# A change to a kernel

A Trainium2 kernel in raw Bass. Each change is traced through the code before it is run; then its result is given, and at the end why.

## The inputs

From the reference program:

~~~python
D_MODEL = 2048
BATCH = 1
SEQ = 256
DEPTH = 1
CHUNK = 64
EPS = 1e-6
POOL_WIDTH = 1024
POOL_WINDOWS = (2, 4, 8, 16)
N_POOL_GROUPS = 4
POOL_GROUP = POOL_WIDTH // N_POOL_GROUPS
N_Q_HEADS = 16
N_KV_HEADS = 4
HEAD_DIM = 64
ATTN_WIDTH = N_Q_HEADS * HEAD_DIM
KV_WIDTH = N_KV_HEADS * HEAD_DIM
WINDOW = 128
WINDOW_CHUNKS = WINDOW // CHUNK
CONV_WIDTH = 1024
CONV_KERNEL = 31
N_BRANCHES = 3
IN_SPLITS = (POOL_WIDTH, POOL_WIDTH, ATTN_WIDTH, KV_WIDTH, KV_WIDTH, ATTN_WIDTH,
             CONV_WIDTH, CONV_WIDTH, CONV_WIDTH, N_BRANCHES * D_MODEL)
IN_WIDTH = 2 * POOL_WIDTH + 2 * ATTN_WIDTH + 2 * KV_WIDTH + 3 * CONV_WIDTH + N_BRANCHES * D_MODEL
kernel_name = "hybrid_pool_swa_conformer_parallel"
_drawn_inputs = setup_inputs
def setup_inputs(seed: int = 0) -> dict:
    key = jax.random.key(seed)
    ks = jax.random.split(key, 20)
    f32 = jnp.float32
    def nrm(k, shape, scale):
        return jax.random.normal(k, shape, f32) * scale
    L, D = DEPTH, D_MODEL
    return {
        "x": nrm(ks[0], (BATCH, SEQ, D), 1.0),
        "c": nrm(ks[1], (BATCH, D), 1.0),
        "norm_g": 1.0 + nrm(ks[2], (L, D), 0.05),
        "w_ada": nrm(ks[3], (L, D, 3 * D), 0.5 * D ** -0.5),
        "b_ada": nrm(ks[4], (L, 3 * D), 0.01),
        "w_in": nrm(ks[5], (L, D, IN_WIDTH), D ** -0.5),
        "pool_w": nrm(ks[6], (L, N_POOL_GROUPS, POOL_GROUP, POOL_GROUP), POOL_GROUP ** -0.5),
        "pool_scale": 1.0 + nrm(ks[7], (L, POOL_WIDTH), 0.1),
        "attn_sink": nrm(ks[8], (L, N_Q_HEADS), 1.0),
        "conv_dw": nrm(ks[9], (L, CONV_KERNEL, CONV_WIDTH), CONV_KERNEL ** -0.5),
        "conv_dw_b": nrm(ks[10], (L, CONV_WIDTH), 0.01),
        "conv_ln_g": 1.0 + nrm(ks[11], (L, CONV_WIDTH), 0.05),
        "conv_ln_b": nrm(ks[12], (L, CONV_WIDTH), 0.01),
        "conv_pw": nrm(ks[13], (L, CONV_WIDTH, CONV_WIDTH), CONV_WIDTH ** -0.5),
        "w_branch_pool": nrm(ks[14], (L, POOL_WIDTH, D), POOL_WIDTH ** -0.5),
        "w_branch_attn": nrm(ks[15], (L, ATTN_WIDTH, D), ATTN_WIDTH ** -0.5),
        "w_branch_conv": nrm(ks[16], (L, CONV_WIDTH, D), CONV_WIDTH ** -0.5),
        "w_out": nrm(ks[17], (L, D, D), D ** -0.5),
        "final_g": 1.0 + nrm(ks[18], (D,), 0.05),
    }
def setup_inputs(seed=0):
    import zlib
    import numpy as np
    out = dict(_drawn_inputs(seed))
    spreads = {}
    factors = {'norm_g': 6.072,
     'b_ada': 8.0,
     'pool_scale': 5.814,
     'attn_sink': 8.0,
     'conv_dw_b': 64.0,
     'conv_ln_g': 49.522,
     'conv_ln_b': 200.0}
    for name, (base, spread) in spreads.items():
        noise = np.random.default_rng([zlib.crc32(name.encode()), seed]).standard_normal(out[name].shape)
        drawn = base * np.exp(spread * noise) if base else spread * noise
        out[name] = __import__('jax').numpy.asarray(drawn.astype(out[name].dtype))
    for name, factor in factors.items():
        out[name] = (out[name] * factor).astype(out[name].dtype)
    return out
~~~

## The kernel

This version passes the check below. Parts that the changes do not touch are left out, as marked.

~~~python
import concourse.bass as bass
from concourse import mybir
from contextlib import ExitStack
P = 128
D_MODEL, SEQ = 2048, 256
TH = SEQ // P
KT = D_MODEL // P
COLS = 512
PK = 4
RING = 4
EPS = 1e-6
BRANCH = 1024
BT = BRANCH // P
TAPS = 31
HEADS, KV_HEADS, HEAD_DIM = 16, 4, 64
GROUP = HEADS // KV_HEADS
CHUNK = 64
WINDOWS = (2, 4, 8, 16)
PAD = 16
SLOT = TAPS - 1 + SEQ
COL_POOL_U, COL_POOL_Z, COL_Q, COL_KV, COL_ATTN_Z = 0, 1024, 2048, 3072, 3584
COL_CONV_A, COL_CONV_B, COL_CONV_Z, COL_GATES = 4608, 5632, 6656, 7680
MASKED = -1e30
V_NORM_G, V_B_ADA, V_POOL_SCALE, V_DW_B, V_LN_G, V_LN_B, V_ROWS = 0, 16, 64, 72, 80, 88, 96
CHUNKS = [("a0", 4), ("b0", 4), ("a1", 4), ("b1", 4), ("u0", 4), ("u1", 4), ("zp0", 4), ("zp1", 4),
# ... lines 26 to 30 left out
OPEN = ("a0", "b0", "a1", "b1", "u0", "u1", "zp0")
QUARTERS = 4
WIDTH = len(OPEN)
OPENING = WIDTH * QUARTERS
STAY = 2
NUM, CHUNK_OF, END = {}, {}, {}
# ... lines 37 to 46 left out
M_END = _m
LOADS = [(_kind, 0, _i) for _kind in ("scale", "shift") for _i in range(4)]
for _k in range(QUARTERS):
    for _j in range(WIDTH):
        LOADS += [("weights", WIDTH * _k + _j, 0)]
        if _k + 1 < QUARTERS and 2 <= _j < 6:
            LOADS += [("shift", _k + 1, _j - 2), ("scale", _k + 1, _j - 2)]
GATE_AFTER = (112, 113, 115, 116, 118, 119, 121, 122, 124, 125, 127, 128, 130, 131, 133, 134)
for _m in range(OPENING, M_END):
    LOADS += [("weights", _m, 0)]
    if _m in GATE_AFTER:
        LOADS += [("gate", *divmod(GATE_AFTER.index(_m), 4))]
LOAD_OF = {load: g for g, load in enumerate(LOADS)}
RAWS = 6
SLOT_OF, BEFORE = [], []
_last = {_s: -1 for _s in range(RAWS)}
for _g in range(len(LOADS)):
    _s = _g % RAWS if _g <= LOAD_OF["weights", WIDTH * (QUARTERS - 1), 0] else min(range(RING), key=_last.get)
    SLOT_OF.append(_s)
    BEFORE.append(_last[_s])
    _last[_s] = _g
def load_of(m):
    return LOAD_OF["weights", m, 0]
def landed(g):
    return 16 * sum(s == SLOT_OF[g] for s in SLOT_OF[:g + 1])
def shifts(g):
    return sum(load[0] == "shift" for load in LOADS[:g + 1])
def raws(g):
    return g + 1 - shifts(g)
TAPS_AT = {m: 4 for m in range(26, 88)}
QUAD = 32
def program(nc, a, out):
    F32 = mybir.dt.float32
    F32R = mybir.dt.float32r
    ALU = mybir.AluOpType
    ACT = mybir.ActivationFunctionType
    AX = mybir.AxisListType.X
    SHARE = 1280
    base = 16512
    KB = 1024
    def at(name, shape, dt, offset):
        return nc.alloc_sbuf_tensor_at(name, shape, dt, offset=base + offset)
    act_h = at("act_h", [P, KT, SEQ], F32R, 0)
    act_l = at("act_l", [P, KT, SEQ], F32R, 16 * KB)
    wh = at("wh", [P, RING, PK, COLS], F32R, 32 * KB)
    wl = at("wl", [P, RING, PK, COLS], F32R, 64 * KB)
    raw = [at(f"raw{s}", [P, PK, COLS], F32, offset * KB) for s, offset in enumerate((96, 104, 112, 120, 128, 184))]
    square_out = at("square_out", [P, D_MODEL], F32, 144 * KB)
    h_tmp = at("h_tmp", [P, PK, SEQ], F32, 136 * KB)
    x_chan = at("x_chan", [P, KT, SEQ], F32, 144 * KB)
    x_tok = at("x_tok", [P, TH, D_MODEL], F32, 160 * KB)
    ada_sums = at("ada_sums", [P, COLS], F32, 176 * KB)
    shift_rows = at("shift_rows", [P, COLS], F32, 178 * KB)
    c_wide = at("c_wide", [P, KT, QUAD], F32, 180 * KB)
    part = {name: at(f"part_{name}", [P, TH, COLS], F32, offset * KB)
            for name, offset in (("a1", 192), ("b1", 196), ("u0", 160), ("u1", 164), ("zp0", 140))}
# ... lines 103 to 137 left out
    ones = at("ones", [P, P], F32, 200 * KB + 512)
# ... lines 139 to 141 left out
    gate_sums = at("gate_sums", [P, COLS], F32, 201 * KB + 2944)
# ... lines 143 to 146 left out
    c_act = small[:, 0:16]
# ... lines 148 to 152 left out
    mod_shift = small[:, 56:60]
# ... lines 154 to 164 left out
    with ctx:
        def bank(name, shape):
            return ctx.enter_context(nc.psum_tensor(name, shape, F32))
        def sem(name):
            return ctx.enter_context(nc.semaphore(name))
        acc = [bank("acc_even", [P, TH, COLS]), bank("acc_odd", [P, TH, COLS])]
        pa = bank("side_a", [P, 2 * COLS])
        pb = bank("side_b", [P, 2 * COLS])
        pa_tok = pa[:, :].rearrange("p (h c) -> p h c", h=TH)
        pb_tok = pb[:, :].rearrange("p (h c) -> p h c", h=TH)
        x_loaded = [sem("x_low_loaded"), sem("x_high_loaded")]
        vec_loaded, tap_loaded = sem("vec_loaded"), sem("tap_loaded")
        c_loaded, sink_loaded, pool_w_loaded = sem("c_loaded"), sem("sink_loaded"), sem("pool_w_loaded")
        gate_b_loaded, x_res_loaded, final_loaded = sem("gate_b_loaded"), sem("x_res_loaded"), sem("final_loaded")
        stored = sem("stored")
        loaded = [sem(f"loaded_{s}") for s in range(RAWS)]
        high_done = sem("high_done")
        raw_done = sem("raw_done")
        shift_done = sem("shift_done")
        used = sem("used")
        acc_free = [sem("acc_even_free"), sem("acc_odd_free")]
        pool_chain, dve_chain = sem("pool_chain"), sem("dve_chain")
        ident_ready, consts_ready, pads_ready = sem("ident_ready"), sem("consts_ready"), sem("pads_ready")
        counts_ready = sem("counts_ready")
        vec_t, vec_ready, c_ready = sem("vec_transposed"), sem("vec_ready"), sem("c_ready")
        c_spread = sem("c_spread")
        first_loaded, first_high, first_low = sem("first_half_loaded"), sem("first_half_high"), sem("first_half_low")
        part_copied, part_added, part_done = sem("part_copied"), sem("part_added"), sem("part_done")
        part_silu = sem("part_silu")
        var_ready, root_ready = sem("var_ready"), sem("root_ready")
        x_squared, x_scaled = sem("x_squared"), sem("x_scaled")
        x_t, x_copied = sem("x_transposed"), sem("x_copied")
        shift_copied = sem("shift_copied")
        mod_t, mod_ready = sem("mod_transposed"), sem("mod_ready")
        h_full, h_high, h_ready = sem("h_full"), sem("h_high"), sem("h_ready")
        glu_ready, glu_t, glu_copied = sem("glu_ready"), sem("glu_transposed"), sem("glu_copied")
        conv_dve, ln_partial = sem("conv_dve"), sem("ln_partial")
# ... lines 202 to 227 left out
        SOURCE = {"a0": (w_in, COL_CONV_A), "a1": (w_in, COL_CONV_A + COLS), "b0": (w_in, COL_CONV_B),
# ... lines 229 to 241 left out
        def freed(name):
            return acc_free[NUM[name] % 2], NUM[name] // 2 + 1
        def sums_of(name):
            return acc[NUM[name] % 2] if name in NUM else pa_tok
        PARTS = WIDTH - STAY
        part_banks = [pa[:, 0:COLS], pa[:, COLS:2 * COLS], pb[:, COLS:2 * COLS]]
        def part_turn(m, h):
            return 2 * (PARTS * (m // WIDTH) + m % WIDTH - STAY) + h
        def scale_columns(q):
            return pb[:, 1:1 + PK] if q else pb[:, COLS:COLS + PK]
        def x_side(b):
            return acc[b % 2][:, :, :].rearrange("p h (t s) -> p (h t) s", s=SEQ)
        UNITS = 2 * KV_HEADS
        PAIRS = GROUP // 2
        def unit_pair(u):
            return u // 4
        def unit_heads(u):
            for n in range(GROUP):
                j = n // PAIRS
                yield n, j, 2 * unit_pair(u) + j, PAIRS * (u // 2 % 2) + n % PAIRS
        def score_step(u):
            return 71 + 2 * u
        @block.sync
        def _(sp):
            sp.dma_start(c_in, a["c"][0].rearrange("(p k) -> p k", k=KT)).then_inc(c_loaded, 16)
            for g, (kind, q, i) in enumerate(LOADS):
                if g == 1:
                    for h in range(TH):
                        sp.dma_start(x_tok[:, h, :], x_rows[:, h, :]).then_inc(x_loaded[h], 16)
                before = BEFORE[g]
                if before >= 0 and LOADS[before][0] == "shift":
                    sp.wait_ge(shift_done, shifts(before))
                elif before >= 0:
                    sp.wait_ge(raw_done, raws(before))
                if kind == "weights":
                    name, piece, _ = CHUNK_OF[q]
                    w, col = SOURCE[name]
                    k0 = PK * piece
                else:
                    w, k0 = w_ada, PK * i
                    col = COLS * q + {"shift": 0, "scale": D_MODEL, "gate": 2 * D_MODEL}[kind]
                first = 0
                if g == load_of(0):
                    first = PK // 2
                    sp.dma_start(raw[SLOT_OF[g]][:, 0:first, :], w[:, k0:k0 + first, col:col + COLS]
                                 ).then_inc(first_loaded, 16)
                sp.dma_start(raw[SLOT_OF[g]][:, first:PK, :], w[:, k0 + first:k0 + PK, col:col + COLS]
                             ).then_inc(loaded[SLOT_OF[g]], 16)
            for h in range(TH):
                sp.wait_ge(out_ready, h + 1)
                sp.dma_start(out_rows[:, h, 0:SHARE], x_res[:, h, 0:SHARE]).then_inc(stored, 16)
            sp.wait_ge(stored, 16 * 2 * TH)
        @block.gpsimd
        def _(pool):
            count = [0]
            def chained(ins):
                count[0] += 1
                ins.then_inc(pool_chain, 1)
                pool.wait_ge(pool_chain, count[0])
            chained(nc.gpsimd.memset(ident[:, :], 0.0))
            nc.gpsimd.affine_select(out=ident[:, :], in_=ident[:, :], compare_op=ALU.not_equal, fill=1.0,
                                    base=0, pattern=[[-1, P]], channel_multiplier=1).then_inc(ident_ready, 1)
            for row, name, rows in ((V_NORM_G, "norm_g", 16), (V_B_ADA, "b_ada", 48),
                                    (V_POOL_SCALE, "pool_scale", 8), (V_DW_B, "conv_dw_b", 8),
                                    (V_LN_G, "conv_ln_g", 8), (V_LN_B, "conv_ln_b", 8)):
                pool.dma_start(vec_rows[row:row + rows, :], a[name][0].rearrange("(r p) -> r p", p=P)
                               ).then_inc(vec_loaded, 16)
            tap_view = a["conv_dw"][0].rearrange("k (t c) -> (k t) c", c=P)
            for i in range(2):
                pool.dma_start(tap_rows[0:124, i, :], tap_view[124 * i:124 * (i + 1), :]).then_inc(tap_loaded, 16)
            pool.dma_start(sinks, a["attn_sink"][0, :].partition_broadcast(P)).then_inc(sink_loaded, 16)
            nc.gpsimd.iota(inv_count[:, 3, :], pattern=[[1, PAD]], base=1, channel_multiplier=0,
                           allow_small_or_imprecise_dtypes=True).then_inc(counts_ready, 1)
            nc.gpsimd.memset(ones[:, :], 1.0)
            chained(nc.gpsimd.memset(mask[:, :], 0.0))
            nc.gpsimd.memset(mask[0:CHUNK, CHUNK:P], MASKED)
            nc.gpsimd.memset(mask[0:CHUNK, P + 3 * CHUNK:P + 4 * CHUNK], MASKED)
            nc.gpsimd.memset(mask[CHUNK:P, P:P + CHUNK], MASKED).then_inc(consts_ready, 1)
            pool.wait_ge(h_ready, KT)
            pool.dma_start(pool_w[:, :, :, :], a["pool_w"][0].rearrange("g (k p) n -> p g k n", p=P)
                           ).then_inc(pool_w_loaded, 16)
            nc.gpsimd.memset(conv_slots[:, 2:BT + 2, 0:TAPS - 1], 0.0)
            nc.gpsimd.memset(pool_in[:, :, 0:PAD], 0.0).then_inc(pads_ready, 1)
            pool.wait_ge(used, END["pw1"])
            pool.dma_start(x_res[:, :, :], x_rows).then_inc(x_res_loaded, 16)
            pool.dma_start(final_rows[:, :], a["final_g"].partition_broadcast(P)).then_inc(final_loaded, 16)
            pool.wait_ge(y_t, 6)
            pool.dma_start(gate_rows[:, :], a["b_ada"][0, 2 * D_MODEL:3 * D_MODEL].partition_broadcast(P)
                           ).then_inc(gate_b_loaded, 16)
        @block.scalar
        def _(act):
            def split(m):
                if m < M_END:
                    g = load_of(m)
                    act.wait_ge(loaded[SLOT_OF[g]], landed(g))
                    if m >= RING:
                        act.wait_ge(used, m - RING + 1)
                    nc.scalar.activation(wh[:, m % RING], raw[SLOT_OF[g]][:, :, :], ACT.Copy).then_inc(high_done, 1)
            def evacuate(name, dst, func):
                act.wait_ge(used, END[name])
                nc.scalar.activation(dst, sums_of(name)[:, :, :], func).then_inc(acc_free[NUM[name] % 2], 1)
            def spread(dst, src, ready, count, signal):
                act.wait_ge(ready, count)
                nc.scalar.activation(dst, src, ACT.Copy).then_inc(signal, 1)
            def by_tiles(bank_):
                return bank_[:, :].rearrange("p (t s) -> p t s", t=4)
            act.wait_ge(c_loaded, 16)
            nc.scalar.activation(c_act, c_in, ACT.Silu).then_inc(c_ready, 1)
            for h in range(TH):
                act.wait_ge(x_loaded[h], 16)
                if h:
                    act.wait_ge(x_squared, h)
                nc.scalar.activation(square_out[:, :], x_tok[:, h, :], ACT.Square,
                                     accum_out=x_sum[:, h:h + 1]).then_inc(x_squared, 1)
            act.wait_ge(var_ready, 1)
            nc.scalar.activation(x_rstd, x_var, ACT.Sqrt).then_inc(root_ready, 1)
            for b in range(4):
                spread(x_chan[:, 4 * b:4 * b + 4, :], x_side(b), x_t, b + 1, x_copied)
            def copy_shift(q):
                spread(shift_rows[:, :], pb[:, 0:COLS], shift_done, 4 * (q + 1), shift_copied)
            def first_split(half):
                g = load_of(0)
                tiles = slice(PK // 2 * half, PK // 2 * (half + 1))
                if half:
                    act.wait_ge(loaded[SLOT_OF[g]], landed(g))
                else:
                    act.wait_ge(first_loaded, 16)
                nc.scalar.activation(wh[:, 0, tiles, :], raw[SLOT_OF[g]][:, tiles, :], ACT.Copy
                                     ).then_inc(high_done if half else first_high, 1)
            def modulate_tile(t):
                act.wait_ge(mod_ready, 1)
                nc.scalar.activation(act_h[:, t, :], x_chan[:, t, :], ACT.Identity, scale=mod_scale[:, t:t + 1],
                                     bias=mod_shift[:, t:t + 1]).then_inc(h_high, 1)
            def modulate(q):
                act.wait_ge(mod_ready, q + 1)
                act.wait_ge(h_ready, PK * q)
                for t in range(PK):
                    last = nc.scalar.activation(h_tmp[:, t, :], x_chan[:, PK * q + t, :], ACT.Identity,
                                                scale=mod_scale[:, t:t + 1], bias=mod_shift[:, t:t + 1])
                last.then_inc(h_full, 1)
                act.wait_ge(h_full, q)
                nc.scalar.activation(act_h[:, PK * q:PK * q + PK, :], h_tmp[:, :, :], ACT.Copy).then_inc(h_high, PK)
            def keep(m):
                act.wait_ge(used, m + 1)
                for h in range(TH):
                    nc.scalar.activation(part[CHUNK_OF[m][0]][:, h, :], part_banks[part_turn(m, h) % 3], ACT.Copy
                                         ).then_inc(part_copied, 1)
# ... lines 389 to 415 left out
            def softmax_exp(u):
                width = P * (u % 2 + 1)
                act.wait_ge(max_ready, u + 1)
                for g in range(GROUP):
                    cols = slice(g * width, (g + 1) * width)
                    nc.scalar.activation(probs[:, cols], probs[:, cols], ACT.Exp, bias=neg_max[:, g:g + 1],
                                         accum_out=denom[:, g:g + 1])
                nc.scalar.activation(sink_exp, sink_exp, ACT.Exp).then_inc(exp_done, 1)
            def copy_probs(u):
                width = COLS * (u % 2 + 1)
                act.wait_ge(probs_td, u + 1)
                nc.scalar.activation(probs_t[:, :, :].rearrange("p k c -> p (k c)")[:, 0:width],
                                     pb[:, 0:width], ACT.Copy).then_inc(probs_copied, 1)
            def take_q(i):
                name = f"q{i}"
                act.wait_ge(used, END[name])
                for h in range(TH):
                    last = nc.scalar.activation(
                        q_tok[:, h, :].rearrange("p (g k d) -> p k g d", k=2, g=GROUP),
                        sums_of(name)[:, h, :].rearrange("p (k g d) -> p k g d", k=2, g=GROUP), ACT.Copy)
                last.then_inc(acc_free[NUM[name] % 2], 1)
            def gate_sigmoid(name, buffer, merges):
                if merges:
                    act.wait_ge(merged_ready, merges)
                evacuate(name, gate_sig[buffer][:, :, :], ACT.Sigmoid)
            def square_result(j, h, ready):
                act.wait_ge(res_ready, ready)
                if j or h:
                    act.wait_ge(res_squared, TH * j + h)
                nc.scalar.activation(square_dump, x_res[:, h, bass.ts(j, COLS)], ACT.Square,
                                     accum_out=out_sums[:, 4 * h + j:4 * h + j + 1]).then_inc(res_squared, 1)
            for m in range(OPENING - WIDTH - RING + 1, M_END):
# ... lines 448 to 465 left out
                if m in (35, 37):
                    b = (m - 35) // 2
                    act.wait_ge(y_t, 1 + b)
                    for t in range(4):
                        k = 4 * b + t
                        last = nc.scalar.activation(y_h[:, k, :], (pb, pa)[b][:, bass.ts(t, SEQ)], ACT.Copy,
                                                    scale=vec[:, V_POOL_SCALE + k:V_POOL_SCALE + k + 1])
                    last.then_inc(y_high, 1)
                if m == 59:
                    evacuate("za0", zs_attn[:, :, 0:COLS], ACT.Silu)
# ... lines 476 to 518 left out
                if m == 99:
                    act.wait_ge(ln_scaled, 1)
                    for t in range(BT):
                        last = nc.scalar.activation(conv_slots[:, t, 0:SEQ], conv_slots[:, t, 0:SEQ], ACT.Silu,
                                                    scale=vec[:, V_LN_G + t:V_LN_G + t + 1],
                                                    bias=vec[:, V_LN_B + t:V_LN_B + t + 1])
                    last.then_inc(ln_silu, 1)
                if m == 100:
                    act.wait_ge(ln_silu, 1)
# ... lines 528 to 550 left out
        def _(dve):
            count = [0]
            def chained(ins):
                count[0] += 1
                ins.then_inc(dve_chain, 1)
                dve.wait_ge(dve_chain, count[0])
            def split(m):
                if m < M_END:
                    dve.wait_ge(high_done, m + 1)
                    nc.vector.tensor_tensor(wl[:, m % RING], raw[SLOT_OF[load_of(m)]][:, :, :],
                                            wh[:, m % RING].bitcast(F32), ALU.subtract).then_inc(raw_done, 1)
            def low_halves(number, dst_h, dst_l, src):
                dve.wait_ge(y_high, number)
                nc.vector.tensor_tensor(dst_l, src[:, :].rearrange("p (t s) -> p t s", t=4),
                                        dst_h.bitcast(F32), ALU.subtract).then_inc(y_ready, 1)
            def inverse_root(root, var, tmp, number):
                dve.wait_ge(root_ready, number)
                chained(nc.vector.reciprocal(root, root))
                chained(nc.vector.scalar_tensor_tensor(tmp, root, -0.5, root, ALU.mult, ALU.mult))
                chained(nc.vector.tensor_tensor(tmp, tmp, var, ALU.mult))
                chained(nc.vector.scalar_tensor_tensor(root, tmp, 1.5, root, ALU.add, ALU.mult))
            def vectors():
                dve.wait_ge(vec_t, 1)
                nc.vector.tensor_copy(vec[:, :], pa[:, 0:V_ROWS])
                nc.vector.tensor_copy(taps[:, :].rearrange("p (i r) -> p i r", i=2),
                                      pa[:, 128:640].rearrange("p (i r) -> p i r", i=2)[:, :, 0:124]
                                      ).then_inc(vec_ready, 1)
                dve.wait_ge(vec_ready, 1)
                scale_b = vec[:, V_B_ADA + KT:V_B_ADA + 2 * KT]
                chained(nc.vector.tensor_scalar(scale_b, scale_b, 1.0, None, ALU.add))
            def scale_piece(q, i):
                g = LOAD_OF["scale", q, i]
                if q and i == 0:
                    dve.wait_ge(mod_t, q)
                dve.wait_ge(loaded[SLOT_OF[g]], landed(g))
                if i:
                    dve.wait_ge(raw_done, raws(LOAD_OF["scale", q, i - 1]))
                for t in range(PK):
                    src, column = raw[SLOT_OF[g]][:, t, :], c_act[:, PK * i + t:PK * i + t + 1]
                    if i == 0 and t == 0:
                        last = nc.vector.tensor_scalar(ada_sums[:, :], src, column, None, ALU.mult)
                    else:
                        last = nc.vector.scalar_tensor_tensor(ada_sums[:, :], src, column, ada_sums[:, :],
                                                              ALU.mult, ALU.add)
                    if t < PK - 1:
                        chained(last)
                last.then_inc(raw_done, 1)
            def first_split_rest():
                tiles = slice(PK // 2, PK)
                dve.wait_ge(high_done, 1)
                nc.vector.tensor_tensor(wl[:, 0, tiles, :], raw[SLOT_OF[load_of(0)]][:, tiles, :],
                                        wh[:, 0, tiles, :].bitcast(F32), ALU.subtract).then_inc(raw_done, 1)
            def first_split_tile(t):
                dve.wait_ge(first_high, 1)
                nc.vector.tensor_tensor(wl[:, 0, t, :], raw[SLOT_OF[load_of(0)]][:, t, :], wh[:, 0, t, :].bitcast(F32),
                                        ALU.subtract).then_inc(first_low, 1)
            def modulation_columns(q):
                k = PK * q
                dve.wait_ge(mod_t, q + 1)
                if q:
                    dve.wait_ge(h_high, PK * q)
                chained(nc.vector.tensor_tensor(mod_scale, scale_columns(q), vec[:, V_B_ADA + KT + k:V_B_ADA + KT + k + 4],
                                                ALU.add))
                nc.vector.tensor_tensor(mod_scale, mod_scale, vec[:, V_NORM_G + k:V_NORM_G + k + 4], ALU.mult)
                groups = pb[:, 0:COLS].rearrange("p (t g r) -> p t g r", t=PK, g=PK)[:, :, :, 0]
                chained(nc.vector.tensor_reduce(mod_shift, groups, AX, ALU.add))
                nc.vector.tensor_tensor(mod_shift, mod_shift, vec[:, V_B_ADA + k:V_B_ADA + k + 4], ALU.add
                                        ).then_inc(mod_ready, 1)
            def hidden_tile(t):
                dve.wait_ge(mod_ready, 1)
                chained(nc.vector.tensor_scalar(h_tmp[:, t, :], x_chan[:, t, :], mod_scale[:, t:t + 1],
                                                mod_shift[:, t:t + 1], ALU.mult, ALU.add))
                dve.wait_ge(h_high, t + 1)
                nc.vector.tensor_tensor(act_l[:, t, :], h_tmp[:, t, :], act_h[:, t, :].bitcast(F32), ALU.subtract
                                        ).then_inc(h_ready, 1)
            def hidden_low(q):
                dve.wait_ge(h_high, PK * (q + 1))
                nc.vector.tensor_tensor(act_l[:, PK * q:PK * q + PK, :], h_tmp[:, :, :],
                                        act_h[:, PK * q:PK * q + PK, :].bitcast(F32), ALU.subtract).then_inc(h_ready, PK)
            def add_part(m):
                total = part[CHUNK_OF[m][0]]
                dve.wait_ge(used, m + 1)
                dve.wait_ge(part_copied, 2 * PARTS)
                for h in range(TH):
                    nc.vector.tensor_tensor(total[:, h, :], part_banks[part_turn(m, h) % 3], total[:, h, :], ALU.add
                                            ).then_inc(part_added, 1)
            def last_part(name):
                total = part[name][:, :, :]
                dve.wait_ge(used, END[name])
                dve.wait_ge(part_added, 4 * PARTS)
                ins = nc.vector.tensor_tensor(total, sums_of(name)[:, :, :], total, ALU.add)
                if name in NUM:
                    ins.then_inc(acc_free[NUM[name] % 2], 1)
                    dve.wait_ge(*freed(name))
                    nc.vector.engine_nop().then_inc(part_done, 1)
                else:
                    ins.then_inc(part_done, 1)
            dve.wait_ge(c_ready, 1)
            nc.vector.tensor_copy(c_wide[:, :, :], c_act.unsqueeze(2).broadcast_to([P, KT, QUAD])).then_inc(c_spread, 1)
            scale_piece(0, 0)
            dve.wait_ge(x_squared, 2)
            nc.vector.tensor_scalar(x_var, x_sum, 1.0 / D_MODEL, EPS, ALU.mult, ALU.add).then_inc(var_ready, 1)
            dve.wait_ge(var_ready, 1)
            inverse_root(x_rstd, x_var, newton, 1)
            for h in range(TH):
                last = nc.vector.tensor_scalar(x_tok[:, h, :], x_tok[:, h, :], x_rstd[:, h:h + 1], None, ALU.mult)
            last.then_inc(x_scaled, 1)
            scale_piece(0, 1)
            scale_piece(0, 2)
# ... lines 660 to 716 left out
            def pool_windows(i):
                dve.wait_ge(u_copied, i + 1)
                for g in (2 * i, 2 * i + 1):
# ... lines 720 to 735 left out
                    if g == 2 * i:
                        chained(last)
                last.then_inc(mixed_ready, 1)
            def pool_gated(i):
                half = zs_pool[:, :, bass.ts(i, COLS)]
                dve.wait_ge(pool_mm, i + 1)
                if i:
                    dve.wait_ge(*freed("zp1"))
                else:
                    dve.wait_ge(part_silu, 2)
                nc.vector.tensor_tensor(half, (pb_tok, pa_tok)[i], pool_silu[i][:, :, :], ALU.mult
                                        ).then_inc(pool_z_used, 1)
            def score_max(u):
# ... lines 749 to 759 left out
                else:
                    dve.wait_ge(sink_loaded, 16)
                    dve.wait_ge(consts_ready, 1)
                nc.vector.scalar_tensor_tensor(masked, scores, HEAD_DIM ** -0.5,
                                               shown.unsqueeze(1).broadcast_to([P, GROUP, width]),
                                               ALU.mult, ALU.add).then_inc(scores_read, 1)
                dve.wait_ge(scores_read, u + 1)
                chained(nc.vector.tensor_reduce(row_max, masked, AX, ALU.max))
# ... lines 768 to 770 left out
            def denominators(u):
                dve.wait_ge(exp_done, u + 1)
                chained(nc.vector.tensor_tensor(denom, denom, sink_exp, ALU.add))
                nc.vector.reciprocal(inv_den, denom).then_inc(denom_ready, 1)
            def attend(u):
                h = u % 2
                dve.wait_ge(pv_done, u + 1)
                dve.wait_ge(denom_ready, u + 1)
                dve.wait_ge(*freed(f"za{unit_pair(u)}"))
                for n, _, hkv, g in unit_heads(u):
                    z = zs_attn[:, h, bass.ts(hkv * GROUP + g, HEAD_DIM)]
                    last = nc.vector.scalar_tensor_tensor(z, pb[:, bass.ts(n, HEAD_DIM)], inv_den[:, n:n + 1], z,
                                                          ALU.mult, ALU.mult)
                last.then_inc(attn_ready, 1)
            def merge(branch, j):
                name = "b" + branch + str(j)
# ... lines 787 to 795 left out
                else:
                    nc.vector.tensor_tensor(gates, sums_of(name)[:, :, :], gates, ALU.mult
                                            ).then_inc(acc_free[NUM[name] % 2], 1)
                    dve.wait_ge(*freed(name))
                    nc.vector.tensor_tensor(total, total, gates, ALU.add).then_inc(merged_ready, 1)
            def gate_piece(q, i):
                g = LOAD_OF["gate", q, i]
                dve.wait_ge(loaded[SLOT_OF[g]], landed(g))
                if q and i == 0:
                    dve.wait_ge(gate_rows_mm, q)
                for t in range(PK):
# ... lines 807 to 809 left out
                    else:
                        if t:
                            dve.wait_ge(gate_summed, 12 * q + 3 * i + t)
                        else:
                            dve.wait_ge(raw_done, raws(LOAD_OF["gate", q, i - 1]))
                        last = nc.vector.scalar_tensor_tensor(gate_sums[:, :], src, column, gate_sums[:, :],
                                                              ALU.mult, ALU.add)
                    last.then_inc(gate_summed if t < PK - 1 else raw_done, 1)
            def residual(j):
                name, cols = f"o{j}", bass.ts(j, COLS)
                dve.wait_ge(used, END[name])
                if j:
                    dve.wait_ge(res_ready, j)
                nc.vector.tensor_tensor(out_tmp[:, :, :], sums_of(name)[:, :, :],
                                        gate_rows[:, cols].unsqueeze(1).broadcast_to([P, TH, COLS]), ALU.mult
                                        ).then_inc(acc_free[NUM[name] % 2], 1)
                dve.wait_ge(*freed(name))
                nc.vector.tensor_tensor(x_res[:, :, cols], x_res[:, :, cols], out_tmp[:, :, :], ALU.add
                                        ).then_inc(res_ready, 1)
            def scale_result(j):
                cols = bass.ts(j, COLS)
                if j == 0:
                    dve.wait_ge(final_loaded, 16)
                dve.wait_ge(res_squared, TH * (j + 1))
                nc.vector.tensor_tensor(x_res[:, :, cols], x_res[:, :, cols],
                                        final_rows[:, cols].unsqueeze(1).broadcast_to([P, TH, COLS]), ALU.mult)
            taps_done = 0
            for m in range(OPENING - WIDTH - RING + 1, M_END):
# ... lines 838 to 853 left out
                if m in (36, 38):
                    b = (m - 36) // 2
                    dve.wait_ge(y_high, 1 + b)
                    for t in range(4):
                        k = 4 * b + t
                        last = nc.vector.scalar_tensor_tensor(y_l[:, k, :], (pb, pa)[b][:, bass.ts(t, SEQ)],
                                                              vec[:, V_POOL_SCALE + k:V_POOL_SCALE + k + 1],
                                                              y_h[:, k, :].bitcast(F32), ALU.mult, ALU.subtract)
                    last.then_inc(y_ready, 1)
                if m in (88, 91):
                    b = (m - 88) // 3
# ... lines 865 to 882 left out
                if m == 98:
                    dve.wait_ge(ln_sq_summed, 1)
                    nc.vector.tensor_scalar(ln_stat[:, :], pa[:, COLS:COLS + SEQ], 1.0 / BRANCH, EPS,
                                            ALU.mult, ALU.add).then_inc(var_ready, 1)
                    dve.wait_ge(var_ready, 2)
                    inverse_root(ln_rstd[:, :], ln_stat[:, :], ln_newton[:, :], 2)
# ... lines 889 to 905 left out
                if m in (116, 122, 128, 134):
# ... lines 907 to 909 left out
                    row = gate_rows[:, bass.ts(q, COLS)]
                    nc.vector.tensor_tensor(row, row, pa[:, 0:COLS], ALU.add).then_inc(gate_added, 1)
                if m in (131, 133, 135, 137):
                    j = (m - 131) // 2
# ... lines 914 to 938 left out
            for h in range(TH):
                rest = x_res[:, h, cols]
                dve.wait_ge(tile_summed, h + 1)
                chained(nc.vector.tensor_tensor(out_tmp[:, h, :], sums_of("o3")[:, h, :], gate_rows[:, cols],
                                                ALU.mult))
                nc.vector.tensor_tensor(rest, rest, out_tmp[:, h, :], ALU.add).then_inc(res_ready, 1)
                dve.wait_ge(res_squared, 3 * TH + h + 1)
                total = out_sum[:, h:h + 1]
                chained(nc.vector.tensor_reduce(total, out_sums[:, 4 * h:4 * h + 4], AX, ALU.add))
                nc.vector.tensor_scalar(total, total, 1.0 / D_MODEL, EPS, ALU.mult, ALU.add).then_inc(var_ready, 1)
                chained(nc.vector.tensor_tensor(rest, rest, final_rows[:, cols], ALU.mult))
                dve.wait_ge(var_ready, 3 + h)
# ... lines 951 to 955 left out
        def _(pe):
            def products(lhs_h, lhs_l, k, slot, i, sums, h, begin, end):
                tokens = slice(P * h, P * (h + 1))
                xh, xl = lhs_h[:, k, tokens], lhs_l[:, k, tokens]
                nc.tensor.matmul(sums, xh, wh[:, slot, i, :], start=begin, stop=False)
                nc.tensor.matmul(sums, xh, wl[:, slot, i, :], start=False, stop=False)
                return nc.tensor.matmul(sums, xl, wh[:, slot, i, :], start=False, stop=end)
            def piece(lhs_h, lhs_l, k0, m, sums, first, last):
                pe.wait_ge(raw_done, raws(load_of(m)))
                for i in range(PK):
                    for h in range(TH):
                        ins = products(lhs_h, lhs_l, k0 + i, m % RING, i, sums[:, h, :], h,
                                       first and i == 0, last and i == PK - 1)
                ins.then_inc(used, 1)
            def first_piece(sums):
                for i in range(PK):
                    pe.wait_ge(h_ready, i + 1)
                    if i < PK // 2:
                        pe.wait_ge(first_low, i + 1)
                    if i == PK // 2:
                        pe.wait_ge(raw_done, raws(load_of(0)))
                    for h in range(TH):
                        ins = products(act_h, act_l, i, 0, i, sums[:, h, :], h, i == 0, False)
                ins.then_inc(used, 1)
            def transpose4(dst, src, ready):
                for t in range(4):
                    for h in range(TH):
                        ins = nc.tensor.transpose(dst[:, SEQ * t + P * h:SEQ * t + P * (h + 1)],
                                                  src(h, t), ident[:, :])
                ins.then_inc(ready, 1)
            def block_of(buf, col=0):
                return lambda h, t: buf[:, h, col + P * t:col + P * (t + 1)]
            def shift_piece(q, i):
                g = LOAD_OF["shift", q, i]
                pe.wait_ge(loaded[SLOT_OF[g]], landed(g))
                if q and i == 0:
                    pe.wait_ge(mod_ready, q)
                for t in range(PK):
                    rows = slice(QUAD * t, QUAD * (t + 1))
                    ins = nc.tensor.matmul(pb[rows, 0:COLS], c_wide[:, PK * i + t, :], raw[SLOT_OF[g]][:, t, :],
                                           start=(i == 0), stop=(i == 3), tile_position=(0, QUAD * t))
                ins.then_inc(shift_done, 1)
            def scale_sums(q):
                pe.wait_ge(raw_done, raws(LOAD_OF["scale", q, 3]))
                pe.wait_ge(consts_ready, 1)
                for t in range(PK):
                    ins = nc.tensor.matmul(scale_columns(q)[:, t:t + 1], ada_sums[:, P * t:P * (t + 1)], ones[:, 0:1],
                                           start=True, stop=True)
                return ins
            def modulation(q):
                pe.wait_ge(shift_copied, q + 1)
                for t in range(PK):
                    ins = nc.tensor.transpose(pb[:, P * t:P * (t + 1)], shift_rows[:, P * t:P * (t + 1)], ident[:, :])
                if q:
                    ins = scale_sums(q)
                ins.then_inc(mod_t, 1)
            def halves(m):
                pe.wait_ge(raw_done, raws(load_of(m)))
                for h in range(TH):
                    turn = part_turn(m, h)
                    if 3 <= turn < 3 + 2 * PARTS:
                        pe.wait_ge(part_copied, turn - 2)
                    elif turn >= 3:
                        pe.wait_ge(part_added, turn - 2 - 2 * PARTS)
                    for i in range(PK):
                        ins = products(act_h, act_l, PK * (m // WIDTH) + i, m % RING, i, part_banks[turn % 3], h,
                                       i == 0, i == PK - 1)
                ins.then_inc(used, 1)
            def x_transposes(b):
                if b >= 2:
                    pe.wait_ge(x_copied, b - 1)
                dst = x_side(b)
                for t in range(4):
                    for h in range(TH):
                        ins = nc.tensor.transpose(dst[:, t, P * h:P * (h + 1)],
                                                  x_tok[:, h, COLS * b + P * t:COLS * b + P * (t + 1)], ident[:, :])
                ins.then_inc(x_t, 1)
# ... lines 1033 to 1042 left out
            pe.wait_ge(tap_loaded, 16 * 2)
            nc.tensor.transpose(pa[:, 0:V_ROWS], vec_rows[0:V_ROWS, :], ident[0:V_ROWS, 0:V_ROWS])
            nc.tensor.transpose(pa[:, 128:252], tap_rows[0:124, 0, :], ident[0:124, 0:124])
            nc.tensor.transpose(pa[:, 384:508], tap_rows[0:124, 1, :], ident[0:124, 0:124]).then_inc(vec_t, 1)
            shift_piece(0, 2)
            scale_sums(0)
            shift_piece(0, 3)
            modulation(0)
            pe.wait_ge(x_copied, 4)
            pe.wait_ge(vec_ready, 1)
            for k in range(QUARTERS - 1):
                if k:
                    pe.wait_ge(h_ready, PK * (k + 1))
                for j in range(WIDTH):
                    m = WIDTH * k + j
                    if m == 0:
                        first_piece(sums_of(OPEN[0]))
                    elif j < STAY:
                        piece(act_h, act_l, PK * k, m, sums_of(OPEN[j]), k == 0, False)
                    else:
                        halves(m)
                    if 1 <= j < 5:
                        shift_piece(k + 1, j - 1)
                    if j == 5:
                        modulation(k + 1)
            pe.wait_ge(h_ready, KT)
            def pool_mix(i):
                pe.wait_ge(mixed_ready, i + 1)
                pe.wait_ge(pool_w_loaded, 16)
                pe.wait_ge(u_copied, i + 1)
                dst = (pb, pa)[i]
                for h in range(TH):
                    for gg in range(2):
                        g = 2 * i + gg
                        for k in range(2):
                            lo = PAD + P * h
                            ins = nc.tensor.matmul(dst[:, COLS * h + SEQ * gg:COLS * h + SEQ * (gg + 1)],
                                                   pool_in[:, 2 * g + k, lo:lo + P], pool_w[:, g, k, :],
                                                   start=(k == 0), stop=(k == 1))
                ins.then_inc(pool_mm, 1)
            def unit_scores(u):
                h = u % 2
                width = P * (h + 1)
                if u:
                    pe.wait_ge(scores_read, u)
                pe.wait_ge(q_copied, 1 + min(u, 1))
                pe.wait_ge(k_copied, 1)
                for n, j, hkv, g in sorted(unit_heads(u), key=lambda head: (head[3], head[1])):
                    rows = slice(HEAD_DIM * j, HEAD_DIM * (j + 1))
                    ins = nc.tensor.matmul(pa[:, SEQ * n:SEQ * n + width], q_chan[rows, unit_pair(u), g, P * h:P * (h + 1)],
                                           k_chan[rows, unit_pair(u), 0:width], start=True, stop=True)
                ins.then_inc(scores_done, 1)
            def unit_transpose(u):
                h = u % 2
                width = P * (h + 1)
                pe.wait_ge(exp_done, u + 1)
                if u:
                    pe.wait_ge(attn_ready, u)
                for kt in range(h + 1):
                    for g in range(GROUP):
                        ins = nc.tensor.transpose(pb[:, COLS * kt + P * g:COLS * kt + P * (g + 1)],
                                                  probs[:, g * width + P * kt:g * width + P * (kt + 1)], ident[:, :])
                ins.then_inc(probs_td, 1)
            def unit_values(u):
                h = u % 2
                pe.wait_ge(probs_copied, u + 1)
                for n, _, hkv, _ in unit_heads(u):
                    for kt in range(h + 1):
                        ins = nc.tensor.matmul(pb[:, HEAD_DIM * n:HEAD_DIM * (n + 1)],
                                               probs_t[:, kt, P * n:P * (n + 1)],
                                               kv_tok[:, kt, SEQ + HEAD_DIM * hkv:SEQ + HEAD_DIM * (hkv + 1)],
                                               start=(kt == 0), stop=(kt == h))
                ins.then_inc(pv_done, 1)
            def column_sums(dst, ready):
                nc.tensor.matmul(dst, ones[:, :], ln_stat[:, :], start=True, stop=True).then_inc(ready, 1)
            for m in range(OPENING - WIDTH, M_END - RING):
                name, i, pieces = CHUNK_OF[m]
# ... lines 1120 to 1207 left out
                if m in (114, 120, 126, 132):
                    q = (m - 114) // 6
                    pe.wait_ge(raw_done, raws(LOAD_OF["gate", q, 3]))
                    if q:
                        pe.wait_ge(gate_added, q)
# ... lines 1213 to 1234 left out
_INPUTS = ["x", "c", "norm_g", "w_ada", "b_ada", "w_in", "pool_w", "pool_scale", "attn_sink", "conv_dw",
           "conv_dw_b", "conv_ln_g", "conv_ln_b", "conv_pw", "w_branch_pool", "w_branch_attn",
           "w_branch_conv", "w_out", "final_g"]
def kernel(**inputs):
# ... lines 1239 to 1243 left out
    for name in _INPUTS:
        array = np.ascontiguousarray(inputs[name])
        arrays[f"in_{name}"] = array
        args[name] = nc.dram_tensor(f"in_{name}", array.shape, mybir.dt.from_np(array.dtype),
                                    kind="ExternalInput").ap()
    out = nc.dram_tensor("out", (1, SEQ, D_MODEL), mybir.dt.float32, kind="ExternalOutput").ap()
# ... lines 1250 to 1253 left out
~~~

## The check

Each version is built for the chip and then run in the instruction-level simulator with its race detector on. The run must end, and the outputs must be finite and agree with the reference within bounds. A version can fail by a data race, a semaphore race, a deadlock, NaN or inf, wrong values, a read of memory that it has not written, or a refusal by the build. The simulator fills memory that was never written with NaN and refuses most reads of bytes that still belong to an earlier tile.

## Change 1, to the kernel above

~~~diff
--- before.py
+++ after.py
@@ -71,6 +71,12 @@
     return 16 * sum(s == SLOT_OF[g] for s in SLOT_OF[:g + 1])
 def shifts(g):
     return sum(load[0] == "shift" for load in LOADS[:g + 1])
+def by_pool(load):
+    return load[0] == "shift" and load[1] > 0 and load[2] < 2
+def pool_shifts(g):
+    return sum(by_pool(load) for load in LOADS[:g + 1])
+def pe_shifts(g):
+    return shifts(g) - pool_shifts(g)
 def raws(g):
     return g + 1 - shifts(g)
 TAPS_AT = {m: 4 for m in range(26, 88)}
@@ -180,7 +186,7 @@
         loaded = [sem(f"loaded_{s}") for s in range(RAWS)]
         high_done = sem("high_done")
         raw_done = sem("raw_done")
-        shift_done = sem("shift_done")
+        shift_done, pool_summed = sem("shift_done"), sem("shift_summed_by_pool")
         used = sem("used")
         acc_free = [sem("acc_even_free"), sem("acc_odd_free")]
         pool_chain, dve_chain = sem("pool_chain"), sem("dve_chain")
@@ -269,8 +275,10 @@
                     for h in range(TH):
                         sp.dma_start(x_tok[:, h, :], x_rows[:, h, :]).then_inc(x_loaded[h], 16)
                 before = BEFORE[g]
-                if before >= 0 and LOADS[before][0] == "shift":
-                    sp.wait_ge(shift_done, shifts(before))
+                if before >= 0 and by_pool(LOADS[before]):
+                    sp.wait_ge(pool_summed, pool_shifts(before))
+                elif before >= 0 and LOADS[before][0] == "shift":
+                    sp.wait_ge(shift_done, pe_shifts(before))
                 elif before >= 0:
                     sp.wait_ge(raw_done, raws(before))
                 if kind == "weights":
@@ -317,6 +325,24 @@
             nc.gpsimd.memset(mask[0:CHUNK, CHUNK:P], MASKED)
             nc.gpsimd.memset(mask[0:CHUNK, P + 3 * CHUNK:P + 4 * CHUNK], MASKED)
             nc.gpsimd.memset(mask[CHUNK:P, P:P + CHUNK], MASKED).then_inc(consts_ready, 1)
+            pool.wait_ge(c_ready, 1)
+            for q in range(1, QUARTERS):
+                if q > 1:
+                    pool.wait_ge(mod_t, q)
+                for i in range(2):
+                    g = LOAD_OF["shift", q, i]
+                    pool.wait_ge(loaded[SLOT_OF[g]], landed(g))
+                    for t in range(PK):
+                        src, column = raw[SLOT_OF[g]][:, t, :], c_act[:, PK * i + t:PK * i + t + 1]
+                        dst = src if i or t else gate_sums[:, :]
+                        last = nc.gpsimd.tensor_tensor(dst, src, column.broadcast_to([P, COLS]), ALU.mult)
+                        if i or t:
+                            chained(last)
+                            last = nc.gpsimd.tensor_tensor(gate_sums[:, :], gate_sums[:, :], src, ALU.add)
+                        if t < PK - 1:
+                            chained(last)
+                    last.then_inc(pool_summed, 1)
+                    pool.wait_ge(pool_summed, 2 * q - 1 + i)
             pool.wait_ge(h_ready, KT)
             pool.dma_start(pool_w[:, :, :, :], a["pool_w"][0].rearrange("g (k p) n -> p g k n", p=P)
                            ).then_inc(pool_w_loaded, 16)
@@ -358,7 +384,7 @@
             for b in range(4):
                 spread(x_chan[:, 4 * b:4 * b + 4, :], x_side(b), x_t, b + 1, x_copied)
             def copy_shift(q):
-                spread(shift_rows[:, :], pb[:, 0:COLS], shift_done, 4 * (q + 1), shift_copied)
+                spread(shift_rows[:, :], pb[:, 0:COLS], shift_done, pe_shifts(LOAD_OF["shift", q, 3]), shift_copied)
             def first_split(half):
                 g = load_of(0)
                 tiles = slice(PK // 2 * half, PK // 2 * (half + 1))
@@ -614,6 +640,8 @@
                 nc.vector.tensor_tensor(mod_scale, mod_scale, vec[:, V_NORM_G + k:V_NORM_G + k + 4], ALU.mult)
                 groups = pb[:, 0:COLS].rearrange("p (t g r) -> p t g r", t=PK, g=PK)[:, :, :, 0]
                 chained(nc.vector.tensor_reduce(mod_shift, groups, AX, ALU.add))
+                if q:
+                    chained(nc.vector.tensor_tensor(mod_shift, mod_shift, pb[:, 1 + PK:1 + 2 * PK], ALU.add))
                 nc.vector.tensor_tensor(mod_shift, mod_shift, vec[:, V_B_ADA + k:V_B_ADA + k + 4], ALU.add
                                         ).then_inc(mod_ready, 1)
             def hidden_tile(t):
@@ -988,12 +1016,13 @@
             def shift_piece(q, i):
                 g = LOAD_OF["shift", q, i]
                 pe.wait_ge(loaded[SLOT_OF[g]], landed(g))
-                if q and i == 0:
+                first = 2 if q else 0
+                if q and i == first:
                     pe.wait_ge(mod_ready, q)
                 for t in range(PK):
                     rows = slice(QUAD * t, QUAD * (t + 1))
                     ins = nc.tensor.matmul(pb[rows, 0:COLS], c_wide[:, PK * i + t, :], raw[SLOT_OF[g]][:, t, :],
-                                           start=(i == 0), stop=(i == 3), tile_position=(0, QUAD * t))
+                                           start=(i == first), stop=(i == 3), tile_position=(0, QUAD * t))
                 ins.then_inc(shift_done, 1)
             def scale_sums(q):
                 pe.wait_ge(raw_done, raws(LOAD_OF["scale", q, 3]))
@@ -1007,7 +1036,11 @@
                 for t in range(PK):
                     ins = nc.tensor.transpose(pb[:, P * t:P * (t + 1)], shift_rows[:, P * t:P * (t + 1)], ident[:, :])
                 if q:
-                    ins = scale_sums(q)
+                    scale_sums(q)
+                    pe.wait_ge(pool_summed, pool_shifts(LOAD_OF["shift", q, 3]))
+                    for t in range(PK):
+                        ins = nc.tensor.matmul(pb[:, 1 + PK + t:2 + PK + t], gate_sums[:, P * t:P * (t + 1)], ones[:, 0:1],
+                                               start=True, stop=True)
                 ins.then_inc(mod_t, 1)
             def halves(m):
                 pe.wait_ge(raw_done, raws(load_of(m)))
@@ -1061,7 +1094,7 @@
                         piece(act_h, act_l, PK * k, m, sums_of(OPEN[j]), k == 0, False)
                     else:
                         halves(m)
-                    if 1 <= j < 5:
+                    if 3 <= j < 5:
                         shift_piece(k + 1, j - 1)
                     if j == 5:
                         modulation(k + 1)
~~~

### Trace

1. The diff, hunk by hunk.
- Helpers `by_pool`, `pool_shifts`, `pe_shifts`: shift loads with q > 0 and i < 2 are counted apart.
- New semaphore `pool_summed`.
- SP: the wait before refilling a `raw` slot is split three ways.
- GpSimd: new loop; reads `raw`, `c_act`; writes `raw` in place and `gate_sums`; uses `pool_chain`, `pool_summed`, `mod_t`, `loaded`.
- ACT `copy_shift`: new count on `shift_done`.
- DVE `modulation_columns`: adds `pb[:, 5:9]` into `mod_shift`.
- PE `shift_piece`: the group starts at i = 2 for q > 0.
- PE `modulation`: four matmuls of `gate_sums` with `ones` into `pb[:, 5:9]`.
- PE loop: `shift_piece` only for j = 3, 4.

2. Load order and slots. g0-3 scale 0, g4-7 shift 0. Then g8 w0, g9 w1, g10 w2, g11 shift(1,0), g12 scale(1,0), g13 w3, g14 shift(1,1), g15 scale(1,1), g16 w4, g17 shift(1,2), g18, g19 w5, g20 shift(1,3), g21 scale(1,3), g22 w6, g23 w7. Each of the first three quarters takes 15 loads. Pool loads: g11, 14, 26, 29, 41, 44. Up to w21 at g53 the slot is g % 6, so these use slots 5, 2, 2, 5, 5, 2, and each is followed in its slot by g + 6 (17, 20, 32, 35, 47, 50).

3. Counts on `shift_done`. PE increments 4 times for q = 0 and 2 times for each later q: totals 4, 6, 8, 10. `pe_shifts(LOAD_OF["shift", q, 3])`: g7 gives 4; g20 gives 8 - 2 = 6; g35 gives 12 - 4 = 8; g50 gives 16 - 6 = 10. SP at g23 has before = 17 and waits for 7 - 2 = 5, the increment of `shift_piece(1, 2)`. The numbers agree.

4. Counts on `pool_summed`. `2 * q - 1 + i` gives 1, 2 for q = 1, then 3, 4, then 5, 6. `pool_shifts` at g11, 14, 26, 44 is 1, 2, 3, 6; PE waits for 2, 4, 6. One engine increments, and it waits for each value itself, so each wait names one increment.

5. Ordering inside the GpSimd loop. For i = 0, t = 0 the multiply writes `gate_sums` and is chained because `t < PK - 1`. For t = 1, 2 the multiply is chained, then the add is chained. For t = 3 the multiply is chained and the add carries `pool_summed`, followed by `pool.wait_ge(pool_summed, ...)`. The Trainium skill, GPSIMD Engine Reference, warns that consecutive Pool instructions are no barrier; here every dependent pair has a semaphore between. The neighbours before are memsets of `mask`, other bytes. No instruction carries two increments.

6. Is the in-place write to `raw` ordered against the DMAs? The load in: `pool.wait_ge(loaded[SLOT_OF[g]], landed(g))`. The next load into the slot: `sp.wait_ge(pool_summed, pool_shifts(before))`, met by the t = 3 add, which follows all chained instructions of that piece. Could `landed(g)` be met by the next DMA's increments? That DMA is issued only after the same SP wait, so it cannot. PE no longer reads these loads.

7. `gate_sums`: who writes first, and who else touches it? The i = 0, t = 0 multiply writes all 512 columns before the first add reads them. PE reads after `pe.wait_ge(pool_summed, ...)`. The rewrite for q = 2 waits for `mod_t >= 2`; `modulation(0)` gives 1 and `modulation(1)` gives 2, on its last new matmul. The Trainium skill, TensorE: Matmul & The Clock Gate, states that matmuls end in program order, so all four reads are done. DVE's `gate_piece` first writes after loads beyond w112, and DVE has passed `dve.wait_ge(mod_t, q + 1)` for q = 3 by then, which follows the last PE read and, through `pool_summed`, the last Pool write. The bytes are 201 KB + 2944 onward, 2048 long. The neighbouring allocations in lines 103 to 146 are left out, so an early alias cannot be checked.

8. `c_act`: Silu writes it and increments `c_ready`; `pool.wait_ge(c_ready, 1)` precedes the read. `column.broadcast_to([P, COLS])` steps 0 in the free dimension only, partitions from dim 0. All Pool operands are fp32 SBUF; none is PSUM. `ones` is covered by `pe.wait_ge(consts_ready, 1)` in `scale_sums`.

9. PSUM columns. After the transposes DVE reads `groups`, columns 128t + 32g, so 0, 32, 64 and so on. Scale uses 1 to 4, the new sums 5 to 8: disjoint. `start=True` clears bits, not data, per the Trainium skill, PSUM — Partial Sum Buffer. The next `shift_piece(q, 2)` starts with `start=True` per quadrant and waits on `mod_ready >= q`, which now rides after the new DVE read, itself chained. ACT's read of the bank precedes the transposes by `shift_copied`. DVE reads after `mod_t`. The new add has one PSUM input and sits between two chained points. No bank is shared at once.

10. Values. `c_act[p, k]` multiplies k-tile k exactly as in `scale_piece`: column `PK * i + t` with `raw[:, t, :]` loaded from `k0 = PK * i`. Pool sums tiles 0 to 7 per partition; the matmul with `ones[:, 0:1]` sums partitions, giving channel 128t + p in column 5 + t. PE gives tiles 8 to 15 through `groups`, `mod_shift[p, t]` for the same channel. Both parts are added once.

11. Deadlock, q = 1. Pool needs g11 (before g5, `shift_done` 2) and g14 (before g8, w0 split). g17 needs Pool piece 1, g20 piece 2. PE: m3 (g13), `shift_piece(1, 2)` g17, m4 (g16), `shift_piece(1, 3)` g20, m5 (g19), `modulation(1)`. g20 stands after g19, whose before is g13, raw split of w3, needing `used >= 0`; g18 needs scale(1,0) on DVE. Neither needs a later PE step, going by the printed lines.

12. Deadlock, q = 2. Pool waits for `mod_t >= 2`, then g26 (before g20, `shift_done` 6, met before `modulation(1)`) and g29 (before g23, split of w7, `used >= 4`). `modulation(1)` needs only loads up to g21. g32 and g35 then release. g23 now waits for `shift_piece(1, 2)` after m3, as in the old loop, where j = 3 issued the same piece. The `mod_ready` wait on PE moves later, which relaxes it. q = 3 repeats this at +15. The Pool's later `h_ready >= 16` follows `modulation(3)`, after all Pool pieces. The ACT and DVE schedules that call `split`, `copy_shift` and `scale_piece` are left out.

13. Removed waits. `shift_piece(q, 0)` and `(q, 1)` took two `loaded` waits, now on Pool, and the `mod_ready` wait, now at i = 2. Between lies `halves` on `part_banks`, whose `pb[:, COLS:2 * COLS]` is the other bank; for q = 0 `scale_columns(0)` lies there, but `first_piece` waits on `h_ready`, which follows `mod_ready`.

14. Weighing. No printed line shows a race, miscount or cycle. The riskiest new access is the early write of `gate_sums`, closed against PE by `pool.wait_ge(mod_t, q)`; an unseen alias of its bytes remains possible, and a build objection to the broadcast operand on GpSimd is a smaller risk. The forecast is a pass.

Verdict before the run: it passes the check (chance of passing: 77 in 100).

### Result

The version failed with a data race.

~~~text
RaceCondition: Serialization hazard (Pool instruction with Q7 core 0 writing SBUF partitions 64-79 then Pool instruction with Q7 core 4 writing SBUF partitions 64-79): the earlier instruction is Pool instruction #22 and engine Pool is only synchronized with Pool instructions through #19 when the current instruction issues; two Q7 cores both reading, or both writing, the same 16 SBUF partitions at the same time can corrupt data and hang the Pool engine (seen on trn2 hardware). Make the Pool engine wait for the earlier instruction's completion before it issues the current one.
Earlier instruction:
I-542 :  PL Memset out=[dt.float32@mask_109_set+24704:[[384, 64], [1, 64]]] mode=Const constant=4048155338  update:S[consts_ready]++1
Current instruction:
I-545 :  PL TensorTensor wait:S[loaded_5]>=32 out=[dt.float32@gate_sums_110_set:[[512, 128], [1, 512]]] in=[dt.float32@raw5_58_set:[[2048, 128], [1, 512]], dt.float32@small_112_set:[[128, 128], [0, 512]]] op=AluOpType.mult  update:S[pool_chain]++1
~~~

## Trying a fix

Both instructions are on Pool. The earlier one, #22, is `nc.gpsimd.memset(mask[CHUNK:P, P:P + CHUNK], MASKED)`. Q7 cores are counted from the operand's start partition, here 64, so core 0 writes partitions 64-79. The current one, I-545, is the first multiply into `gate_sums`; it starts at partition 0, so core 4 writes 64-79. Its `loaded_5>=32` is the load of g11, and `c_ready` comes from ACT; neither orders it after #22. The last chained instruction, the whole-`mask` memset, is #19. Step 5 looked only at bytes. The change set this off by putting the loop where `pool.wait_ge(h_ready, KT)` used to follow. #22 already increments `consts_ready`, so Pool has to wait for that before the loop. All other printed Pool compute operands start at partition 0.

~~~diff
--- before.py
+++ after.py
@@ -326,4 +326,5 @@
             nc.gpsimd.memset(mask[0:CHUNK, P + 3 * CHUNK:P + 4 * CHUNK], MASKED)
             nc.gpsimd.memset(mask[CHUNK:P, P:P + CHUNK], MASKED).then_inc(consts_ready, 1)
+            pool.wait_ge(consts_ready, 1)
             pool.wait_ge(c_ready, 1)
             for q in range(1, QUARTERS):
~~~

`consts_ready` is raised once, by #22 itself, so the wait names exactly the completion the message asks for. The two `mask` memsets before it start at partition 0 and keep the same core per partition as the loop. No cycle arises, because nothing ahead of #22 on Pool waits for a later step, and no count changes. What remains is a fault the early stop hid, chiefly an unseen alias of `gate_sums` or a left-out schedule; a pass is likely. Chance of passing: 84 in 100.

The patched version passed the check.

The run confirms the wait on `consts_ready` and the loop behind it; the patched version was not run on a chip. The patch cures the fault by adding the missing completion order and keeps the whole change. It gives up only the overlap of the loop's first multiply with the `mask` memset that starts at partition 64. The pass also reports neither risk the forecast named. No other printed place needs the same mend.

## Why change 1 failed

The deciding rule comes from the message: two Q7 cores must not both read, or both write, the same 16 SBUF partitions at the same time, whether or not the bytes are shared. Here both write.

Before change 1 the same memset was protected by `pool.wait_ge(h_ready, KT)`, which follows `consts_ready` through `scale_sums`, `mod_t` and `mod_ready`.

The message reports corruption and hangs on trn2.

The trace in hindsight. Step 5 reached the place and dismissed it: "The neighbours before are memsets of `mask`, other bytes." It assumed that Pool instructions need ordering only when they share bytes, although it had just cited the warning that consecutive Pool instructions are no barrier. Step 8 followed `consts_ready` only to PE.

The load indices, slots and semaphore counts of steps 2 to 4 recount correctly. Step 14's "No printed line shows a race, miscount or cycle" is false and falls with step 5.

To carry over. When a GpSimd compute instruction follows an earlier one whose operand starts at a different partition, so that two Q7 cores would both read, or both write, the same 16 partitions, check that Pool waits, directly or through another engine, on the earlier one's completion before it issues the later one, even where the bytes differ. Check also which existing wait supplied that order and whether the new code now stands ahead of it.
